# A change to a kernel

A Trainium2 kernel in Tile. Each change is traced through the code before it is run; then its result is given, and at the end why.

## The inputs

From the reference program:

~~~python
D_MODEL = 2048
BATCH = 1
SEQ = 256
DEPTH = 1
DEC_BATCH = 1
DEC_SEQ = 32
PAST_LEN = 256
CHUNK = 64
MIX_WIDTH = D_MODEL // 2
SB_HEADS = 8
SB_HEAD_DIM = MIX_WIDTH // SB_HEADS
SB_BLOCK = 128
LRU_WIDTH = MIX_WIDTH
LRU_BLOCKS = 8
LRU_BLOCK_DIM = LRU_WIDTH // LRU_BLOCKS
LRU_CONV = 4
LRU_C = 8.0
SSD_INNER = MIX_WIDTH
SSD_HEAD_DIM = 64
SSD_HEADS = SSD_INNER // SSD_HEAD_DIM
SSD_GROUPS = 2
SSD_STATE = 128
SSD_CONV = 4
SSD_CONV_DIM = SSD_INNER + 2 * SSD_GROUPS * SSD_STATE
N_BRANCH = 3
N_MEM = 256
XA_HEADS = 4
XA_HEAD_DIM = D_MODEL // XA_HEADS
D_FF = 5632
FFN_CONV = 3
NORM_EPS = 1e-6
IN_SIZES = (MIX_WIDTH, MIX_WIDTH, MIX_WIDTH, LRU_WIDTH, LRU_WIDTH, SSD_INNER, SSD_CONV_DIM, SSD_HEADS, N_BRANCH * D_MODEL)
IN_COLS = sum(IN_SIZES)
IN_SPLITS = tuple(int(s) for s in np.cumsum(IN_SIZES)[:-1])
kernel_name = 'hybrid_stickbreak_rglru_ssd_streaming_step'
~~~

The reference program's inputs, by name, type and shape:

~~~text
x_prompt: float32 [1, 256, 2048]
x_sample: float32 [1, 32, 2048]
mem_prompt: float32 [1, 256, 2048]
cache_sb_k: float32 [1, 1, 256, 8, 128]
cache_sb_v: float32 [1, 1, 256, 8, 128]
cache_mem_k: float32 [1, 1, 256, 4, 512]
cache_mem_v: float32 [1, 1, 256, 4, 512]
state_lru_conv: float32 [1, 1, 3, 1024]
state_lru_h: float32 [1, 1, 1024]
state_ssd_conv: float32 [1, 1, 3, 1536]
state_ssd: float32 [1, 1, 16, 64, 128]
state_ffn_conv: float32 [1, 1, 2, 11264]
norm_mix: float32 [1, 2048]
w_in: float32 [1, 2048, 13840]
lru_conv_w: float32 [1, 4, 1024]
lru_conv_b: float32 [1, 1024]
lru_wa: float32 [1, 8, 128, 128]
lru_ba: float32 [1, 1024]
lru_wx: float32 [1, 8, 128, 128]
lru_bx: float32 [1, 1024]
lru_lam: float32 [1, 1024]
ssd_conv_w: float32 [1, 4, 1536]
ssd_conv_b: float32 [1, 1536]
ssd_dt_bias: float32 [1, 16]
ssd_a_log: float32 [1, 16]
ssd_d: float32 [1, 16]
ssd_norm: float32 [1, 1024]
w_branch: float32 [1, 3, 1024, 2048]
w_out: float32 [1, 2048, 2048]
norm_xattn: float32 [1, 2048]
norm_mem: float32 [1, 2048]
w_xq: float32 [1, 2048, 2048]
w_xk: float32 [1, 2048, 2048]
w_xv: float32 [1, 2048, 2048]
w_xo: float32 [1, 2048, 2048]
norm_ffn: float32 [1, 2048]
w_up: float32 [1, 2048, 11264]
ffn_conv_w: float32 [1, 3, 11264]
ffn_conv_b: float32 [1, 11264]
w_down: float32 [1, 5632, 2048]
norm_final: float32 [2048]
~~~

## The kernel

This version passes the check below. Parts that the changes do not touch are left out, as marked.

~~~python
from contextlib import ExitStack
import concourse.bass as bass
import concourse.tile as tile
from concourse import mybir
from concourse._compat import with_exitstack
F32 = mybir.dt.float32
F32R = mybir.dt.float32r
F16 = mybir.dt.float16
BF16 = mybir.dt.bfloat16
I32 = mybir.dt.int32
AF = mybir.ActivationFunctionType
ALU = mybir.AluOpType
AX = mybir.AxisListType
P = 128
NP_ = 256
NS_ = 32
T = NP_ + NS_
D = 2048
KD = D // P
MIXK = 8
DFF = 5632
NFF = DFF // P
EPS = 1e-6
NEG = -1e30
LNEXP_SET = 6
_COLS = {}
# ... lines 27 to 35 left out
NPAR = _n
_OUTS = (
# ... lines 38 to 42 left out
RG_ENDS = (3, 7)
NRAW, NWH, NT, NU, NS, NSD = 5, 6, 55, 66, 13, 3
R_IN, R_UP = 9, 6
SLOT = 12
FED = 5
SCALE_BITS = (77 + 127) << 23
UNSCALE_BITS = (127 - 77) << 23
HALF_EXP = 0x7F800000
class Op:
    def __init__(self, n):
        self.h, self.l, self.inv = [None] * n, [None] * n, None
class Unit:
    def __init__(self, done, banks=1):
        self.done = done
        self.banks = banks
        self.ps = self.inv = self.inv2 = self.both = None
class Item:
    def __init__(self, mode, srcs, segs, op=None, more=0, needs=(), pre=None, group=None, run=None, both=False):
        self.mode, self.srcs, self.segs, self.op, self.more, self.both = mode, srcs, segs, op, more, both
        self.needs, self.pre, self.group, self.run = needs, pre, group, run
        self.n = sum(x.shape[1] for x in srcs)
        self.mms = 24 if mode != "s" and group else 3 * self.n // P
        self.raw = self.h = self.l = self.sq = self.scale = self.inv = None
class Group:
    def __init__(self, n):
        self.n, self.got, self.sq, self.scale, self.inv = n, 0, None, None, None
class Ready:
    def __init__(self, h, l, n):
        self.h, self.l, self.n = h, l, n
    def __call__(self):
        return self
    @property
    def over(self):
        return None not in self.h[:self.n] and None not in self.l[:self.n]
class Step:
    def __init__(self, gen):
        self.gen, self.over, self.wait = gen, False, 0
    def step(self):
        if self.wait:
            self.wait -= 1
        elif not self.over:
            try:
                self.wait = (next(self.gen) or 1) - 1
            except StopIteration:
                self.over = True
@with_exitstack
def encoder_step(ctx: ExitStack, tc: tile.TileContext, A):
    nc = tc.nc
    const = ctx.enter_context(tc.tile_pool(name="const", bufs=1))
    wr_p = ctx.enter_context(tc.tile_pool(name="wr", bufs=NRAW))
    wh_p = ctx.enter_context(tc.tile_pool(name="wh", bufs=NWH))
    t_p = ctx.enter_context(tc.tile_pool(name="t", bufs=NT))
    u_p = ctx.enter_context(tc.tile_pool(name="u", bufs=NU))
    s_p = ctx.enter_context(tc.tile_pool(name="s", bufs=NS))
    q_p = ctx.enter_context(tc.tile_pool(name="q", bufs=48))
    gsq_p = ctx.enter_context(tc.tile_pool(name="gsq", bufs=4))
    mm_p = ctx.enter_context(tc.tile_pool(name="mm", bufs=7 - NSD, space=bass.MemoryType.PSUM))
    z_p = ctx.enter_context(tc.tile_pool(name="z", bufs=1, space=bass.MemoryType.PSUM))
    sd_p = ctx.enter_context(tc.tile_pool(name="sd", bufs=NSD, space=bass.MemoryType.PSUM))
    count = [0]
    def nm(x):
        count[0] += 1
        return f"{x}{count[0]}"
    def tt(dtype=F32, name="t"):
        return t_p.tile([P, T], dtype, tag="t", name=nm(name))
    def ut(name):
        return u_p.tile([P, T], F16, tag="u", name=nm(name))
    def small(name, n=1, dtype=F32):
        return q_p.tile([P, n], dtype, tag="q", name=nm(name))
    def st(name="s", dtype=F32):
        return s_p.tile([P, 512], dtype, tag="s", name=nm(name))
    live = {"sd": 0, "mm": 0}
    def sd():
        live["sd"] += 1
        return sd_p.tile([P, 512], F32, tag="sd", name=nm("sd"))
    def room(n=1):
        while live["sd"] + n > NSD:
            yield
    def free(n=1):
        live["sd"] -= n
    V, G, PE = nc.vector, nc.gpsimd, nc.tensor
    def act(out, in_, f, **kw):
        return nc.scalar.activation(out, in_, f, **kw)
    def load_lnexp():
        return nc.scalar.add_instruction(mybir.InstLoadActFuncSet(
            name=nc.get_next_instruction_name(), act_func_set_id=LNEXP_SET, ins=[], outs=[],
            engine=mybir.EngineType.Activation))
    def mm3(out, a, ca, b, cb, start, stop):
        mm(out, a[0][:, ca], b[0][:, cb], start, False)
        mm(out, a[0][:, ca], b[1][:, cb], False, False)
        mm(out, a[1][:, ca], b[0][:, cb], False, stop)
    def log1p(out, e, u):
        V.tensor_scalar(u, e, 1.0, None, ALU.add)
        act(out, u, AF.Ln)
        stt(u, u, -1.0, e, ALU.add, ALU.subtract)
        V.tensor_tensor(out, out, u, ALU.subtract)
    def mm(out, lhsT, rhs, start, stop):
        PE.matmul(out, lhsT, rhs, start=start, stop=stop, skip_group_check=True)
    def stt(out, a, s, b, op0, op1):
        V.scalar_tensor_tensor(out, a, s, b, op0, op1)
    def load(dst, src):
        nc.sync.dma_start(dst, src)
    def f32(x):
        return x.bitcast(F32)
    gmix = const.tile([P, 16], F32, name="gmix")
    par = const.tile([P, NPAR], F32, name="par")
    def pc(name, i=0, n=1):
        o, _ = _COLS[name]
        return par[:, o + i:o + i + n]
    eps = const.tile([P, 1], F32, name="eps")
    one = const.tile([P, 1], F32, name="one")
    tiny = const.tile([P, 1], F32, name="tiny")
    ones = const.tile([P, P], F32, name="ones")
    nones = const.tile([P, P], F32, name="nones")
    ntri = const.tile([P, P], F32R, name="ntri")
    ident = const.tile([P, P], F32, name="ident")
    bones = const.tile([P, P], BF16, name="bones")
    junk = const.tile([P, 2048], BF16, name="junk")
# ... lines 161 to 171 left out
    def sum_squares(src, out, n):
        with nc.allow_low_precision(reason="the exponent of the sum is what counts"):
            act(junk[:, 0:n], src, AF.Square, accum_out=out)
    def total_mm(ps, sq, n):
        if n > 1:
            b = small("sum", 2, BF16)
            with nc.allow_low_precision(reason="the exponent of the sum is what counts"):
                V.tensor_reduce(b[:, 0:1], sq, AX.X, ALU.add)
            sq = b[:, 0:1]
        mm(ps[:, 0:1], bones, sq, True, True)
    def total_e(ps):
        e = small("e", 1, I32)
        V.tensor_scalar(e, ps[:, 0:1].bitcast(I32), 1, HALF_EXP, ALU.logical_shift_right, ALU.bitwise_and)
        return e
# ... lines 186 to 199 left out
    def scale_of(e, less=0):
        s = small("scale", 1, I32)
        act(s, e, AF.Copy, scale=-1.0, bias=float(SCALE_BITS - (less << 23)))
        return s.bitcast(F32)
    def unscale_of(e, more=0):
        s = small("inv", 1, I32)
        G.tensor_scalar(s, e, float(UNSCALE_BITS + (more << 23)), None, ALU.add)
        return s.bitcast(F32)
    def split_high16(y, n=T, scale=None):
        h = ut("h")
        if scale is None:
            act(h[:, 0:n], y, AF.Copy)
        else:
            act(h[:, 0:n], y, AF.Copy, scale=scale)
        return h
    def split_low16(h, y, n=T, scale=None):
        l = ut("l")
        if scale is None:
            V.tensor_sub(l[:, 0:n], y, h[:, 0:n])
        else:
            stt(l[:, 0:n], y, scale, h[:, 0:n], ALU.mult, ALU.subtract)
        return l
    def split_tiles(op, make, count, pace=1, n=T):
        late = []
        for i in range(0, count, pace):
            now = []
            for k in range(i, min(i + pace, count)):
                y, scale = make(k)
                now.append((k, y, scale, split_high16(y, n, scale)))
            for k, y, scale, h in late:
                op.l[k] = split_low16(h, y, n, scale)
# ... lines 231 to 236 left out
    def split_op(op, ys, sq, pace=1):
        e = yield from total(sq, len(ys))
        scale, op.inv = scale_of(e), unscale_of(e)
        yield
        yield from split_tiles(op, lambda i: (ys[i][:, 0:T], scale), len(ys), pace)
    items = []
    raw_at, sq_at, sc_at, split_at = [0], [0], [0], [0]
    def fetch_w():
        it = items[raw_at[0]]
        if it.pre:
            it.pre()
        it.raw = wr_p.tile([P, 2048], F32, tag="wr", name=nm("wr"))
        at = 0
        for x in it.srcs:
            w = x.shape[1]
            load(it.raw[:, at:at + w], x)
            at += w
        raw_at[0] += 1
    def square_w():
        it = items[sq_at[0]]
        sq_at[0] += 1
        if it.mode == "r" or (it.mode == "h" and it.group):
            return
        g = it.group
        if g and g.sq is None:
            g.sq = gsq_p.tile([P, 4], BF16, tag="gsq", name=nm("gsq"))
        it.sq = g.sq[:, g.got:g.got + 1] if g else small("sq", 2, BF16)[:, 0:1]
        sum_squares(it.raw[:, 0:it.n], it.sq, it.n)
        if g:
            g.got += 1
    def scale_mm(spare):
        it = items[sc_at[0]]
        sc_at[0] += 1
        g = it.group
        it.z = None
        if it.mode == "h" and not (g and g.scale is not None):
            it.z = spare if spare is not None else z_p.tile([P, 512], F32, tag="z", name=nm("z"))
            total_mm(it.z, g.sq if g else it.sq, g.n if g else 1)
        return it
    def scale_e(it):
        if it.z is not None:
            it.e = total_e(it.z)
    def scale_w(it):
        g = it.group
        if it.z is not None:
            it.scale, it.inv = scale_of(it.e), unscale_of(it.e, it.more)
            if g:
                g.scale, g.inv = it.scale, it.inv
        elif it.mode == "h":
            it.scale, it.inv = g.scale, g.inv
    def high_on_dve(i):
        if i < i_ssd or i_br[2] < i < i_xk - 10 or i_xq < i < i_ffn:
            return i % 2 == 0
        if i < i_br[2]:
            return i % 3 == 0
        if i < i_xk + 2:
            return False
        return i % 3 == 0
    def split_high():
# ... lines 296 to 298 left out
        if it.mode == "r":
            it.h = wh_p.tile([P, 1024], F32R, tag="wh", name=nm("wh"))
            act(it.h[:, 0:n], it.raw[:, 0:n], AF.Copy)
        elif it.mode == "h":
            it.h = wh_p.tile([P, 2048], F16, tag="wh", name=nm("wh"))
# ... lines 304 to 308 left out
    def split_low(it):
        n = it.n
        if it.mode == "r":
            it.l = wh_p.tile([P, 1024], F32R, tag="wh", name=nm("wl"))
            V.tensor_sub(it.l[:, 0:n], it.raw[:, 0:n], f32(it.h)[:, 0:n])
        elif it.mode == "h":
            it.l = wh_p.tile([P, 2048], F16, tag="wh", name=nm("wl"))
            stt(it.l[:, 0:n], it.raw[:, 0:n], it.scale, it.h[:, 0:n], ALU.mult, ALU.subtract)
        it.raw = None
    def split_w():
        split_low(split_high())
    def ahead(i, n):
        j = i
        while n and j < len(items) - 1:
            j += 1
            n -= items[j].mode != "s"
        return j + 1
    def stream(i):
        high = []
        def p0():
            for it in scales:
                scale_e(it)
            for it in scales:
                scale_w(it)
            scales.clear()
        def p1():
            while split_at[0] < ahead(i, 2):
                high.append(split_high())
        def p2():
            for it in high:
                split_low(it)
            while raw_at[0] < ahead(i, NRAW + 1):
                fetch_w()
            while sq_at[0] < ahead(i, 4):
                square_w()
        def p3():
            u, _, _, last = items[i].segs[-1]
            spare = u.ps[0][:, 400:401] if last and u.banks == 1 else None
            while sc_at[0] < ahead(i, 3):
                scales.append(scale_mm(spare))
        return p0, p1, p2, p3
    scales = []
    side = []
    def spawn(gen, first=False):
        s = Step(gen)
        if first:
            side.insert(0, s)
        else:
            side.append(s)
        return s
    def tick():
        for s in list(side):
            s.step()
            if s.over:
                side.remove(s)
    def finish(get):
        while not (get() and get().over):
            tick()
    def run_now(gen):
        for _ in gen:
            pass
    def products(it, inv):
        for u, go, first, last in it.segs:
            if first:
                while live["mm"] + u.banks > 7 - NSD:
                    tick()
                live["mm"] += u.banks
                u.ps = [mm_p.tile([P, 512], F32, tag="mm", name=nm("mm")) for _ in range(u.banks)]
# ... lines 377 to 383 left out
    def free_mm(u):
        live["mm"] -= u.banks
    def run_items(lo, hi):
        for i in range(lo, hi):
# ... lines 388 to 397 left out
            if it.run:
                it.run(inv)
            calls, at = products(it, inv), 0
            ns = 4 if it.group else max(1, round(it.mms / SLOT))
            for k in range(ns):
                while at < it.mms * (k + 1) // ns:
                    next(calls)
                    at += 1
                for p in parts[4 * k // ns:4 * (k + 1) // ns]:
                    p()
# ... lines 408 to 411 left out
        def go(it):
            ps = u.ps[0][:, 0:n]
            for k in range(nk):
                h, l = it.h[:, col + k * P:col + (k + 1) * P], it.l[:, col + k * P:col + (k + 1) * P]
                a, b = xh[k0 + k][:, 0:n], xl[k0 + k][:, 0:n]
                mm(ps, h, a, first and k == 0, False)
                yield
                mm(ps, h, b, False, False)
                yield
                mm(ps, l, a, False, last and k == nk - 1)
                yield
        return u, go, first, last
    def add_r(srcs, xh, xl, done, n=T, needs=(), pre=None):
        u = Unit(done)
        k0 = 0
        for c, x in enumerate(srcs):
            nk = x.shape[1] // P
            items.append(Item("r", [x], [still(u, xh, xl, n, k0, nk, 0, c == 0, c == len(srcs) - 1)],
                              needs=needs[c:c + 1], pre=pre if c == len(srcs) - 1 else None))
            k0 += nk
    def add_unit(srcs, op, done, n=T, needs=(), pre=None, more=0, both=False):
        u = Unit(done)
        nk = sum(x.shape[1] for x in srcs) // P
        items.append(Item("h", srcs, [still(u, op.h, op.l, n, 0, nk, 0, True, True)], op, more, needs, pre, both=both))
    def add_units(srcs, op, dones, n=T, needs=(), pre=None, more=0, run=None, both=True):
        segs, col = [], 0
        for x, done in zip(srcs, dones):
            segs.append(still(Unit(done), op.h, op.l, n, 0, x.shape[1] // P, col, True, True))
            col += x.shape[1]
        items.append(Item("h", srcs, segs, op, more, needs, pre, run=run, both=both))
    def ev(u, out, ts=slice(0, T)):
        ps = u.ps[0][:, ts]
        if u.inv is None:
            V.tensor_tensor(out, ps, S[:, ts], ALU.mult)
        else:
            V.tensor_scalar(out, ps, u.inv[:, 0:1], u.inv2[:, 0:1], ALU.mult, ALU.mult)
    def ev_add(u, h):
        stt(h, u.ps[0][:, 0:T], u.both[:, 0:1], h, ALU.mult, ALU.add)
    def norm_scale(sq, out, dim, n=T, more=()):
        yield from room()
        ps = sd()
        mm(ps[:, 0:n], ones, sq[:, 0:n], True, not more)
        for q in more:
            mm(ps[:, 0:n], ones, q[:, 0:n], False, q is more[-1])
        yield from norm_rest(ps, out, dim, n)
    def norm_rest(ps, out, dim, n=T):
        v, tmp = tt()[:, 0:n], tt()[:, 0:n]
        out = out[:, 0:n]
        V.tensor_scalar(v, ps[:, 0:n], 1.0 / dim, EPS, ALU.mult, ALU.add)
        act(out, ps[:, 0:n], AF.Ln, scale=1.0 / dim, bias=eps[:, 0:1])
        free()
        act(out, out, AF.Exp, scale=-0.5)
        yield
        V.tensor_tensor(tmp, out, out, ALU.mult)
        stt(tmp, tmp, -0.5, v, ALU.mult, ALU.mult)
        stt(out, tmp, 1.5, out, ALU.add, ALU.mult)
    def add_square(accum, src, first, n=T):
        if first:
            act(accum[:, 0:n], src, AF.Square)
        else:
            q = tt()
            act(q[:, 0:n], src, AF.Square)
            G.tensor_tensor(accum[:, 0:n], accum[:, 0:n], q[:, 0:n], ALU.add)
    def split_scaled(x, g, n=T):
        h, l = tt(F32R, "xh"), tt(F32R, "xl")
        act(h[:, 0:n], x, AF.Copy, scale=g)
        stt(l[:, 0:n], x, g, f32(h)[:, 0:n], ALU.mult, ALU.subtract)
        return h, l
    def split_plain(x, n=T):
        h, l = tt(F32R, "xh"), tt(F32R, "xl")
        act(h[:, 0:n], x, AF.Copy)
        V.tensor_sub(l[:, 0:n], x, f32(h)[:, 0:n])
        return h, l
    def split_wide(x):
        h, l = st("sh", F32R), st("sl", F32R)
        act(h, x, AF.Copy)
        V.tensor_sub(l, x, f32(h))
        return h, l
    S = const.tile([P, T], F32, name="S")
# ... lines 491 to 494 left out
    def branch_out(n, i, src, dst=None):
        if dst is not None:
            act(dst, src, AF.Copy)
        oy[n][i] = src if dst is None else dst
        sum_squares(src, osq[n][:, i:i + 1], T)
    sb = {}
    negm = st("negm")
    def make_sb_masks():
        G.memset(negm[:, 0:480], 0.0)
        for a, n, base in ((0, 256, 0), (320, 128, 0), (448, 32, 96)):
            G.affine_select(out=negm[:, a:a + n], in_=negm[:, a:a + n], pattern=[[1, n]], compare_op=ALU.is_gt,
                            fill=NEG, base=base, channel_multiplier=-1)
        G.affine_select(out=negm[:, 448:480], in_=negm[:, 448:480], pattern=[[0, 32]], compare_op=ALU.is_ge,
                        fill=NEG, base=-96, channel_multiplier=1)
        tri = tt()
        G.memset(tri[:, 0:P], -1.0)
        G.affine_select(out=tri[:, 0:P], in_=tri[:, 0:P], pattern=[[-1, P]], compare_op=ALU.is_ge, fill=0.0, base=0,
                        channel_multiplier=1)
        V.tensor_copy(ntri, tri[:, 0:P])
    def sb_evac(kind, h):
        def done(u):
            while "S" not in sb:
                yield
            x = tt(name=kind)
            ev(u, x[:, 0:T])
            free_mm(u)
            sb[kind, h] = x
            if kind != "q":
                load(A["kt" if kind == "k" else "vt"][h], x[:, 0:T])
            if kind == "v":
                sb["g", h] = spawn(sb_head(h))
            yield
        return done
    def sb_cache(h):
        def pre():
            kc, vc = tt(name="kc"), tt(name="vc")
            load(kc[:, 0:256], A["ckt"][h])
            load(vc[:, 0:256], A["cv"][h])
            sb["kc", h], sb["vc", h] = kc, vc
        return pre
    def sb_head(h):
        q, k, v = sb.pop(("q", h)), sb.pop(("k", h)), sb.pop(("v", h))
        kc, vc = sb.pop(("kc", h)), sb.pop(("vc", h))
        yield FED
        yield from room(2)
# ... lines 540 to 549 left out
        W = slice(0, 480)
# ... lines 551 to 588 left out
    def taps(name, i):
        n, w = {"lcw": (4, 8), "scw": (4, 12), "fcw": (3, 88)}[name]
        return pc(name, 0, n * w).rearrange("p (n i) -> p n i", i=w)[:, :, i]
    def make_hist(hist, w, s, b, n, k):
        w = pc(w, 0, n * k).rearrange("p (n i) -> p n i", i=k)
        s = pc(s, 0, (n - 1) * k).rearrange("p (i h) -> p i h", h=n - 1)
        tmp = tt()
        for t in range(n - 1):
            for d in range(t + 1, n):
                G.tensor_tensor(tmp[:, 0:k], w[:, n - 1 - d, :], s[:, :, n - 1 + t - d], ALU.mult)
                G.tensor_tensor(hist[:, :, t], tmp[:, 0:k], pc(b, 0, k) if d == t + 1 else hist[:, :, t], ALU.add)
# ... lines 600 to 628 left out
    def silu_half(ch):
        th = tt(name="th")
        act(th[:, 0:T], ch[:, 0:T], AF.Tanh)
        yield
        stt(ch[:, 0:T], th[:, 0:T], 1.0, ch[:, 0:T], ALU.add, ALU.mult)
    lcv = const.tile([P, 8, 2, 3], F32, name="lcv")
    lh = const.tile([P, 8, 2], F32, name="lh")
    lp_c = const.tile([P, 8], F32, name="lp_c")
    lp_m2c = const.tile([P, 8], F32, name="lp_m2c")
    lp_ba = const.tile([P, 8], F32, name="lp_ba")
    lp_bx = const.tile([P, 8], F32, name="lp_bx")
    rg = {}
    hist_l = const.tile([P, 8, 3], F32, name="hist_l")
    def make_rg_params():
        make_hist(hist_l, "lcw", "lcs", "lcb", 4, 8)
        lam = pc("lam", 0, 8)
        V.scalar_tensor_tensor(lp_c, lam, -1.0, lam, ALU.mult, ALU.min)
        act(lp_ba, lp_c, AF.Exp)
        log1p(lp_c, lp_ba, lp_bx)
        V.tensor_scalar(lp_m2c, lam, -1.0, 0.0, ALU.mult, ALU.max)
        V.tensor_add(lp_c, lp_c, lp_m2c)
        V.tensor_scalar(lp_m2c, lp_c, -4.0, None, ALU.mult)
        V.tensor_scalar(lp_c, lp_c, 2.0, None, ALU.mult)
        V.tensor_scalar(lp_ba, pc("lba", 0, 8), 0.5, None, ALU.mult)
        V.tensor_scalar(lp_bx, pc("lbx", 0, 8), 0.5, None, ALU.mult)
    def rg_lx(j):
        def done(u):
            rg["xc", j] = yield from conv(u, 4, taps("lcw", j), pc("lcb", j), hist_l[:, j], lcv[:, j])
        return done
    def rg_pre(j):
        def pre():
            w = tt(name="rgw")
            load(w[:, 0:256], A["lwax"][j])
            rg["w", j] = w
        return pre
    def rg_lg(j):
        def done(u):
            g, q = tt(name="lg"), tt()
            ev(u, g[:, 0:T])
            free_mm(u)
            yield
            act(q[:, 0:T], g[:, 0:T], AF.Square)
            yield
            V.tensor_scalar(q[:, 0:T], q[:, 0:T], 0.044715, 1.0, ALU.mult, ALU.add)
            V.tensor_tensor(q[:, 0:T], q[:, 0:T], g[:, 0:T], ALU.mult)
            rg["lg", j], rg["q", j] = g, q
            if j in RG_ENDS:
                rg["g", j] = spawn(rg_group(j))
        return done
    def rg_group(last):
        C = slice(0, T)
# ... lines 680 to 682 left out
        for j in js:
            xc, w = rg.pop(("xc", j)), rg.pop(("w", j))
            g, q = rg.pop(("lg", j)), rg.pop(("q", j))
            yield from room(2)
            rp, ip = sd(), sd()
# ... lines 688 to 729 left out
    scv = const.tile([P, 12, 2, 3], F32, name="scv")
    hist_s = const.tile([P, 12, 3], F32, name="hist_s")
    row16 = const.tile([P, 16], F32R, name="row16")
    pair8 = const.tile([P, 8], F32, name="pair8")
    par2 = const.tile([P, 2], F32, name="par2")
    side2 = const.tile([P, P], F32, name="side2")
    ss = {}
    def make_ssd_params():
# ... lines 738 to 740 left out
        a = const.tile([P, 1], F32, name="ssa")
# ... lines 742 to 756 left out
    def ssd_dt(u):
        x = tt(name="dt")
        ev(u, x[:, 0:T])
        free_mm(u)
        ss["gdt"] = spawn(ssd_dt_gen(x))
    def ssd_dt_gen(x):
        C = slice(0, T)
# ... lines 764 to 801 left out
        for i in range(2):
            d = tt(name="dxT")
            V.tensor_copy(d[:, 0:48].rearrange("p (j k e) -> p k j e", k=3, e=2),
                          ps[:, 48 + 48 * i:96 + 48 * i].rearrange("p (k j e) -> p k j e", k=3, e=2))
            dx.append(d)
        free()
        ch, cl = split_plain(cum[:, C])
# ... lines 809 to 821 left out
    def ssd_conv(i, then):
        def done(u):
            then((yield from conv(u, 4, taps("scw", i), pc("scb", i), hist_s[:, i], scv[:, i])))
        return done
    def ssd_b(g):
        def then(x):
            ss["B"] = x
        return then
    def ssd_c(g):
        def then(x):
            ss["gbc"] = spawn(ssd_bc_gen(g, ss.pop("B"), x))
        return then
    def ssd_bc_gen(g, b, c):
# ... lines 835 to 852 left out
    def ssd_x(j):
        def then(x):
            ss["x", j] = x
        return then
    def ssd_pre(j):
        def pre():
            h0, h0t = tt(name="h0"), tt(name="h0t")
            load(h0[:, 0:128], A["sh0"][j])
            load(h0t[:, 0:128], A["sh0t"][j])
            ss["h0", j], ss["h0t", j] = h0, h0t
        return pre
    def ssd_z(j):
        def done(u):
            z = tt(name="z")
            ev(u, z[:, 0:T])
            free_mm(u)
            ss["g", j] = spawn(ssd_pair(j, z, (ss["gdt"], ss["gbc"])))
        return done
    def ssd_pair(j, z, deps):
        for d in deps:
            while not d.over:
                yield
        C = slice(0, T)
        g = j // 4
        x = ss.pop(("x", j))
        h0, h0t = ss.pop(("h0", j)), ss.pop(("h0t", j))
        bt, cb, c = ss["bt", g], ss["cb", g], ss["c", g]
        cum, ct = ss["cum"], ss["cumT"]
# ... lines 881 to 889 left out
        for hh in range(2):
# ... lines 891 to 904 left out
            V.tensor_tensor(e[:, 0:416], e[:, 0:416], cb[:, 0:416], ALU.mult)
            ms.append(e)
        yield from room()
        xp = sd()
# ... lines 909 to 952 left out
        if j % 4 == 3:
            sc = tt(name="ssS")
            while not all(("yg", i) in ss for i in range(4 * g, 4 * g + 4)):
                yield
            yield FED
            yield from norm_scale(ss.pop(("acc", g)), sc, 512)
            yield
            for i in range(4 * g, 4 * g + 4):
                y = ss.pop(("yg", i))
                stt(y[:, C], y[:, C], pc("sgn", i), sc[:, C], ALU.mult, ALU.mult)
                yield
# ... lines 964 to 968 left out
    C = slice(0, T)
    def gate_evac(j):
        def done(u):
            g = tt(name="gate")
            act(g[:, C], u.ps[0][:, C], AF.Tanh, scale=u.both[:, 0:1])
            free_mm(u)
            gate[j] = g
            gate["n"] = gate.get("n", 0) + 1
            if gate["n"] == 3 * KD:
                gate["last gate"] = True
        return done
    def branch_evac(n, j):
        def done(u):
            g = gate.pop(j)
            if n == 0:
                merged[j] = g
# ... lines 985 to 1000 left out
    def x_again(j):
        def pre():
            xre[j] = tt(name="xre")
            load(xre[j][:, C], A["xt"][j])
        return pre
    def normed_later(j, h, key, name, op, parts=False):
# ... lines 1007 to 1020 left out
        if last:
            yield
            yield from norm_scale(norm.pop("acc"), S, D, more=[last])
            xa[key] = spawn(split_normed(op, [t[:, C] for t in hres], name, S))
    def out_evac(j):
        def done(u):
            h = xre.pop(j)
            ev_add(u, h[:, C])
            free_mm(u)
# ... lines 1030 to 1061 left out
    def gains(name, src):
        sq, g = small("gsum", 2, BF16), const.tile([P, 16], F32, name="s" + name)
        sum_squares(src, sq[:, 0:1], 16)
        e = yield from total(sq[:, 0:1], 1)
        s = scale_of(e, 6)
        V.tensor_scalar(g, src, s[:, 0:1], None, ALU.mult)
        gain[name] = (g, unscale_of(e, 6))
    def split_normed(op, xs, name, scale, n=T):
        while name not in gain:
            yield
        g, op.inv = gain[name]
        def make(i):
            y = tt()
            stt(y[:, 0:n], xs[i], g[:, i:i + 1], scale[:, 0:n], ALU.mult, ALU.mult)
            return y[:, 0:n], None
        yield from split_tiles(op, make, len(xs), 1, n)
# ... lines 1078 to 1080 left out
    Sm = const.tile([P, NP_], F32, name="Sm")
    def mem_gen():
        a = tt(name="macc")
        M = slice(0, NP_)
        def fetched(j):
            r = tt(name="mraw")
            load(r[:, M], A["memt"][j])
            return r
        raws = [fetched(j) for j in range(2)]
        yield 4
        for j in range(KD):
            if j + 2 < KD:
                raws.append(fetched(j + 2))
            add_square(a, raws[j][:, M], j == 0, NP_)
            raws[j] = None
# ... lines 1096 to 1101 left out
        for j in range(KD):
            if j + 2 < KD:
                raws.append(fetched(j + 2))
            r = raws[j]
            raws[j] = None
            while j == KD // 2 and "last gate" not in gate:
                yield
            stt(r[:, M], r[:, M], g[:, j:j + 1], Sm, ALU.mult, ALU.mult)
# ... lines 1110 to 1118 left out
    XS = 512 ** -0.5
    def xq_evac(j):
        def done(u):
            q = tt(name="qx")
            stt(q[:, C], u.ps[0][:, C], u.both, S, ALU.mult, ALU.mult)
            free_mm(u)
            qx[j] = q
        return done
    def mk_evac(j):
        def done(u):
            m = tt(name="mk")
            ev(u, m[:, 0:NP_], slice(0, NP_))
            free_mm(u)
            load(A["mk"][j], m[:, 0:NP_])
            xa["mk", j] = m
            if j % 4 == 3:
                xa["sc", j // 4] = spawn(score_gen(j // 4))
        return done
    def mv_evac(h):
        def done(u):
            while h and not (("av", h - 1) in xa and xa["av", h - 1].over):
                yield
            for i, ps in enumerate(u.ps):
                m = st("mv")
                act(m, ps, AF.Copy, scale=u.both[:, 0:1])
                load(A["mv"][h, i], m)
                yield
                xa["mv", h, i] = split_wide(m)
            free_mm(u)
            xa["av", h] = spawn(av_gen(h))
# ... lines 1149 to 1162 left out
    def sample_gen():
        while qx[0] is None:
            yield
        def fetch(h):
            out = []
            for i in range(2):
                k = st("cmk")
                load(k, A["cmkt"][h, i])
                out.append(k)
            return out
        nxt = fetch(0)
        tp = None
        for h in range(4):
            ck = nxt
            while qx[4 * h + 3] is None:
                yield
            yield FED
# ... lines 1180 to 1195 left out
        for mt in range(2):
            PE.transpose(sp[:, mt * 128:(mt + 1) * 128], s1[:, mt * 128:(mt + 1) * 128], ident)
        yield
        yield from softmax_rows(sp, e, 1)
        yield FED
        yield from room()
        pp = sd()
        for mt in range(2):
            PE.transpose(pp[:, mt * 128:(mt + 1) * 128], e[:, mt * 128:(mt + 1) * 128], ident)
        yield
        act(s1[:, 0:256], pp[:, 0:256], AF.Copy)
        free()
        xa["ps"] = s1
    def score_gen(h):
        while qx[4 * h + 3] is None or (h and ("av", h - 1) not in xa):
            yield
        qs, ks = [], []
        for k in range(4):
            qs.append(split_plain(qx[4 * h + k][:, 0:256], 256))
            yield
            ks.append(split_plain(xa.pop(("mk", 4 * h + k))[:, 0:NP_], NP_))
            yield
        yield FED
        yield from room()
        sp = sd()
        for lt in range(2):
            for k in range(4):
                mm3(sp[:, lt * 256:(lt + 1) * 256], qs[k], slice(lt * 128, (lt + 1) * 128),
                    ks[k], slice(0, 256), k == 0, k == 3)
            yield
        qs = ks = None
        e = st("prob")
        yield from softmax_rows(sp, e, 2)
        yield FED
        yield from room()
        pp = sd()
        for mt in range(2):
            for lt in range(2):
                PE.transpose(pp[:, mt * 256 + lt * 128:mt * 256 + lt * 128 + 128],
                             e[:, lt * 256 + mt * 128:lt * 256 + mt * 128 + 128], ident)
        yield
        xa["pt", h] = split_wide(pp)
        free()
    def av_gen(h):
        for d in [xa["sc", h], xa["smp"]] + ([xa["av", h - 1]] if h % 2 else []):
            while not d.over:
                yield
        pt, psm = xa.pop(("pt", h)), xa["ps"]
        mv = [xa.pop(("mv", h, i)) for i in range(2)]
        cv = [st("cmv") for _ in range(2)]
        for i in range(2):
            load(cv[i], A["cmv"][h, i])
        yield 3
        for dt in range(4):
            yield from room()
            op = sd()
            d = slice(dt * 128, dt * 128 + 128)
            for mt in range(2):
                mm3(op[:, 0:256], mv[mt], d, pt, slice(mt * 256, (mt + 1) * 256), mt == 0, mt == 1)
            for mt in range(2):
                mm(op[:, 256:288], cv[mt][:, d], psm[:, mt * 128 + h * 32:mt * 128 + h * 32 + 32], mt == 0, mt == 1)
            yield
            i = 4 * h + dt
            oxy[i] = tt(name="ox")
            act(oxy[i][:, C], op[:, C], AF.Copy)
            sum_squares(op[:, C], oxsq[i // 8][:, i % 8:i % 8 + 1], T)
            free()
            yield
        if h % 2:
            yield from split_op(op_ox[h // 2], oxy[4 * h - 4:4 * h + 4], oxsq[h // 2])
    def xo_evac(j, half):
        def done(u):
            h = hres[j]
            ev_add(u, h[:, C])
            free_mm(u)
            if half == 0:
                return
            yield
            yield from normed_later(j, h[:, C], "f", "g_ffn", op_f, True)
        return done
    fcv = const.tile([P, 2 * NFF, 2, 2], F32, name="fcv")
    hist_f = const.tile([P, 2 * NFF, 2], F32, name="hist_f")
    ff = {}
    blocks = [(b * 8, min(8, NFF - b * 8)) for b in range((NFF + 7) // 8)]
    op_fa = [Op(n) for _, n in blocks]
    fay, fsq = [None] * NFF, {}
    def make_ffn_params():
        for c in [pc("fcw", i * 88, NFF) for i in range(3)] + [pc("fcb", 0, NFF)]:
            G.tensor_scalar(c, c, 0.5, 1.0, ALU.mult, ALU.mult)
        make_hist(hist_f, "fcw", "fcs", "fcb", 3, 2 * NFF)
    def ffn_conv(u, i):
        return conv(u, 3, taps("fcw", i), pc("fcb", i), hist_f[:, i], fcv[:, i])
    def up_g(j):
        def done(u):
            x = yield from ffn_conv(u, j)
            yield
            th = tt()
            act(th[:, C], x[:, C], AF.Tanh)
            yield
            stt(x[:, C], th[:, C], 1.0, x[:, C], ALU.add, ALU.mult)
            ff[j] = x
        return done
    def up_v(j):
        def done(u):
            x = yield from ffn_conv(u, NFF + j)
            g = ff.pop(j)
            V.tensor_tensor(g[:, C], g[:, C], x[:, C], ALU.mult)
            yield
            b = j // 8
            j0, n = blocks[b]
            if j == j0:
                fsq[b] = small("fsq", n, BF16)
            sum_squares(g[:, C], fsq[b][:, j - j0:j - j0 + 1], T)
            fay[j] = g
            if j == j0 + n - 1:
                yield
                ff["g", b].gen = split_op(op_fa[b], fay[j0:j0 + n], fsq[b])
                side.append(ff["g", b])
        return done
    YGROUPS = ((0, 1), (1, 2), (2, 4), (4, 7), (7, 10), (10, 13), (13, 16))
    def ytiles(j):
        return next(g for g in YGROUPS if g[0] <= j < g[1])
    def down_evac(j, last):
        def done(u):
            h = hres[j]
            ev_add(u, h[:, C])
            free_mm(u)
            if not last:
                return
            if j == 0:
                norm["acc"] = tt(name="acc")
            if j == KD - 1:
                norm["last"] = tt()
                act(norm["last"][:, C], h[:, C], AF.Square)
            else:
                add_square(norm["acc"], h[:, C], j == 0)
            y0, y1 = ytiles(j)
            if j == y0:
                norm["y"] = wr_p.tile([P, 1024], F32, tag="wr", name=nm("y")) if y1 - y0 > 1 else tt(name="y")
            y = norm["y"][:, (j - y0) * T:(j - y0 + 1) * T]
            act(y, h[:, C], AF.Copy, scale=pc("g_fin", j))
            hres[j] = (norm["y"], y)
        return done
    win = lambda i: [A["w_in"][i, c] for c in range(2)]
    two = lambda name, j: [A[name][j, c] for c in range(2)]
    n_in = [0]
    def w_in(i, done, pre=None, more=0, both=False):
        n_in[0] += 1
        if n_in[0] <= R_IN:
            srcs = win(i)
            if n_in[0] <= 3:
                srcs = [srcs[0][:, 0:512], srcs[0][:, 512:1024], srcs[1]]
            add_r(srcs, xh, xl, done, pre=pre)
        else:
            add_unit(win(i), op_x, done, pre=pre, more=more, both=both, needs=[lambda: xa.get("x")] if n_in[0] == R_IN + 1 else ())
    for h in range(8):
        for n, kind in enumerate("qkv"):
            w_in(8 * n + h, sb_evac(kind, h), pre=sb_cache(h) if kind == "v" else None)
    items[0:9] = [items[i] for i in (0, 3, 1, 4, 6, 7, 2, 5, 8)]
    i_rg = len(items)
    for j in range(8):
        w_in(24 + j, rg_lx(j), pre=rg_pre(j))
        w_in(32 + j, rg_lg(j))
    heavy = items[i_rg:]
    del items[i_rg:]
    def split_branch(n, gens):
        def go():
            for g in gens:
                while not (g() and g().over):
                    yield
            yield from split_op(op_o[n], oy[n], osq[n])
        return spawn(go())
    def gates(n, js):
        for i in js:
            w_in(61 + 16 * n + i, gate_evac(i), more=-1, both=True)
    def branch_phase(n):
        if n == 2:
            gates(n, range(KD))
        for j in range(0, KD, 2):
            if n < 2:
                gates(n, (j, j + 1))
            add_units([A["w_br"][n, i, 0] for i in (j, j + 1)], op_o[n], [branch_evac(n, i) for i in (j, j + 1)],
                      needs=[lambda: xa.get(("o", n))] if j == 0 else ())
    at = len(items)
    w_in(60, ssd_dt)
    for g in range(2):
        w_in(56 + g, ssd_conv(8 + g, ssd_b(g)))
        w_in(58 + g, ssd_conv(10 + g, ssd_c(g)))
        for j in range(4 * g, 4 * g + 4):
            w_in(48 + j, ssd_conv(j, ssd_x(j)), pre=ssd_pre(j))
            w_in(40 + j, ssd_z(j))
    heavy += items[at:]
    del items[at:]
    branch_phase(0)
    branch_phase(1)
    light = items[at:]
    del items[at:]
    lead = 8
    i_ssd = at + 32 - lead
    first_br1 = light[24]
    items += heavy[:lead]
    del heavy[:lead]
    while heavy or light:
        for part in (heavy, light):
            if part:
                items.append(part.pop(0))
    i_br = [at, items.index(first_br1), len(items)]
    branch_phase(2)
    def xk(js):
        for j in js:
            add_unit(two("w_xk", j), op_mem, mk_evac(j), n=NP_, needs=[lambda: mem_step.get("g")] if j == 0 else ())
    def mv_mm(u, k0, first, last):
        def go(it):
            for k in range(4):
                for mt, ps in enumerate(u.ps):
                    a, b = [x[k0 + k][:, mt * 128:(mt + 1) * 128] for x in (op_mem.h, op_mem.l)]
                    h, l = it.h[:, k * 512:(k + 1) * 512], it.l[:, k * 512:(k + 1) * 512]
                    mm(ps, a, h, first and k == 0, False)
                    yield
                    mm(ps, a, l, False, False)
                    yield
                    mm(ps, b, h, False, last and k == 3)
                    yield
        return u, go, first, last
    def xv(h):
        u = Unit(mv_evac(h), 2)
        for c in range(4):
            items.append(Item("h", [A["w_xv"][h, 2 * c + i] for i in range(2)], [mv_mm(u, 4 * c, c == 0, c == 3)],
                              op_mem, group=groups[h], both=c == 3))
    groups = [Group(4) for _ in range(4)]
    i_xk = len(items)
    xk(range(0, 6))
    i_out = len(items)
    for j in range(KD):
        add_unit(two("w_out", j), op_m, out_evac(j), pre=x_again(j), more=-1, both=True,
                 needs=[lambda: xa.get("m")] if j == 0 else ())
    xk(range(6, 8))
    xv(0)
    i_xq = len(items)
    for j in range(KD):
        add_unit(two("w_xq", j), op_h, xq_evac(j), needs=[lambda: xa.get("h")] if j == 0 else (), both=True)
    first = [items[i] for i in (i_rg, i_ssd, i_xk, i_xq)]
    first_br = [items[i] for i in i_br]
    at = 60
    for h in range(4):
        for c in range(4):
            items.insert(at, Item("s", [A["w_xv"][h, 2 * c + i] for i in range(2)], (), group=groups[h]))
            at += 4
    i_rg, i_ssd, i_xk, i_xq = [items.index(x) for x in first]
    i_br = [items.index(x) for x in first_br]
    i_mem = len(items)
    mem_step = {}
    for h in range(1, 4):
        if h > 1:
            xk(range(4 * h, 4 * h + 4))
        xv(h)
    i_xo = len(items)
    def xo(js, half, needs=()):
        add_units([A["w_xo"][j, half] for j in js], op_ox[half], [xo_evac(j, half) for j in js], needs=needs)
    av = lambda h: [lambda: xa.get(("av", h))]
    for half in range(2):
        for j in range(0, KD, 2):
            xo((j, j + 1), half, av(2 * half + 1) if j == 0 else ())
    def up(b):
        j0, n = blocks[b]
        for j in range(j0, j0 + n):
            for i, done in ((j, up_g(j)), (NFF + j, up_v(j))):
                if 2 * j < R_UP:
                    add_r(two("w_up", i), hh_, hl_, done, needs=[Ready(hh_, hl_, 8 * c + 8) for c in range(2)])
                else:
                    add_unit(two("w_up", i), op_f, done, needs=[lambda: xa.get("f")] if 2 * j == R_UP and i == j else ())
    def down(b):
        n = blocks[b][1]
        w = 16 // n
        for j in range(0, KD, w):
            js = range(j, j + w)
            add_units([A["w_dn"][i, b] if n == 8 else A["w_dl"][i] for i in js], op_fa[b],
                      [down_evac(i, b == len(blocks) - 1) for i in js], needs=[lambda: ff["g", b]] if j == 0 else ())
    i_ffn = len(items)
    up(0)
    for b in range(1, len(blocks)):
        up(b)
        down(b - 1)
    i_last = len(items)
    down(len(blocks) - 1)
    def fetch_x(ks):
        for k in ks:
            load(xin[k][:, C], A["xt"][k])
    def split_x(ks):
        for k in ks:
            xh[k], xl[k] = split_scaled(xin[k][:, C], gmix[:, k:k + 1])
    E = mybir.EngineType
    ctx.enter_context(tc.manual_schedule(engines={E.PE, E.Activation, E.DVE, E.Pool}))
    load_lnexp()
    for b in range(len(blocks)):
        ff["g", b] = Step(None)
    fetch_w()
    load(gmix, A["par"][:, 0:16])
    fetch_x(range(0, 4))
    fetch_w()
    fetch_x(range(4, 6))
    fetch_w()
    fetch_x(range(6, 8))
    fetch_w()
    fetch_w()
    fetch_x(range(8, 16))
    load(par, A["par"])
    sq_at[0] = sc_at[0] = 4
    split_w()
    split_x(range(0, 4))
    split_w()
    split_x(range(4, 6))
    split_w()
    split_x(range(6, 8))
    split_w()
    make_sb_masks()
    run_items(0, 2)
    split_x(range(8, 12))
    run_items(2, 4)
    split_x(range(12, 16))
    acc2 = tt(name="acc")
    for k in range(KD):
        if k in (4, 8):
            run_items(k // 4 + 3, k // 4 + 4)
        q = (acc, acc2)[k] if k < 2 else tt()
        act(q[:, C], xin[k][:, C], AF.Square)
        if k > 1:
            a = (acc, acc2)[k % 2]
            (G, V)[k % 2].tensor_tensor(a[:, C], a[:, C], q[:, C], ALU.add)
    spawn(gains("g_mix", gmix))
    def first_norm(a, b):
        yield 2
        yield from norm_scale(a, S, D, more=[b])
        sb["S"] = True
    spawn(first_norm(acc, acc2), True)
    acc2 = None
    run_items(6, 8)
    xs = [t[:, C] for t in xin]
    xa["x"] = spawn(split_normed(op_x, xs, "g_mix", S))
    xin = xs = None
    run_items(8, i_rg - 8)
    make_rg_params()
    xa["o", 0] = split_branch(0, [lambda h=h: sb.get(("g", h)) for h in range(8)])
    run_items(i_rg - 8, i_ssd - 8)
    make_ssd_params()
    for n in ("g_x", "g_mem", "g_ffn"):
        spawn(gains(n, pc(n, 0, 16)))
    run_items(i_ssd - 8, i_br[1] - 20)
    xa["o", 1] = split_branch(1, [lambda j=j: rg.get(("g", j)) for j in RG_ENDS])
    run_items(i_br[1] - 20, i_br[2])
    xa["o", 2] = split_branch(2, [lambda j=j: ss.get(("g", j)) for j in range(8)])
    mem_step["g"] = spawn(mem_gen())
    run_items(i_br[2], i_xk)
    def merged_split():
        while gate.get("merged", 0) < KD:
            yield
        yield from split_op(op_m, merged, msq, 2)
    xa["m"] = spawn(merged_split())
    run_items(i_xk, i_xq)
    xa["smp"] = spawn(sample_gen())
    make_ffn_params()
    run_items(i_xq, i_last)
    while side:
        tick()
    load_lnexp()
    run_items(i_last, len(items))
    while side:
        tick()
    load(A["lcv"], lcv)
    load(A["lh"], lh)
    load(A["scv"], scv)
    load(A["fcv"], fcv)
    run_now(norm_scale(norm.pop("acc"), S, D, more=[norm.pop("last")]))
    for j in range(KD):
        V.tensor_tensor(hres[j][1], hres[j][1], S, ALU.mult)
        j0, j1 = ytiles(j)
        if j + 1 == j1:
            load(A["y"][j0:j + 1].rearrange("j p t -> p j t"),
                 hres[j][0][:, 0:(j + 1 - j0) * T].rearrange("p (j t) -> p j t", t=T))
def kernel(**inputs):
    import numpy as _np
    import concourse.bacc as _bacc
    import concourse.tile as _tile
    from concourse import mybir as _mybir
    from concourse.bass_utils import run_bass_kernel_spmd as _run
    x = {k: _np.asarray(v) for k, v in inputs.items()}
    f = _np.float32
    def tiles(w):
        k, m = w.shape
        return w.reshape(k // 1024, 8, 128, m // 128, 128).transpose(3, 0, 2, 1, 4).reshape(m // 128, k // 1024, 128, 1024)
    def feat(v):
        v = v.reshape(-1, v.shape[-1])
        return v.reshape(v.shape[0], -1, 128).transpose(2, 1, 0)
    def cols(v):
        v = v.reshape(-1, v.shape[-1])
        return v.reshape(v.shape[0], -1, 128).transpose(2, 0, 1).reshape(128, -1)
    def head_pad(v):
        out = _np.zeros((128, 1), f)
        out[0:16, 0] = v.reshape(-1)
        return out
    w_in = x["w_in"][0]
    dt_pad = _np.zeros((D, 128), f)
# ... lines 1598 to 1636 left out
    A = {}
    for name, a in arrays.items():
        A[name] = nc.dram_tensor(f"in_{name}", a.shape, _mybir.dt.from_np(a.dtype), kind="ExternalInput").ap()
    for name, shape in _OUTS:
        A[name] = nc.dram_tensor(f"out_{name}", shape, F32, kind="ExternalOutput").ap()
# ... lines 1642 to 1648 left out
    def conv(v):
        n = v.shape[1]
        return [v[:, :, g].transpose(2, 1, 0).reshape(-1, n * 128) for g in range(2)]
# ... lines 1652 to 1655 left out
    def out(v):
        return _np.ascontiguousarray(v)
# ... lines 1658 to 1669 left out
~~~

## The check

Each version is built for the chip and then run in the instruction-level simulator with its race detector on. The run must end, and the outputs must be finite and agree with the reference within bounds. A version can fail by a data race, a semaphore race, a deadlock, NaN or inf, wrong values, a read of memory that it has not written, or a refusal by the build. The simulator fills memory that was never written with NaN and refuses most reads of bytes that still belong to an earlier tile. Tile gives a tile its slot at its first write; tiles of one tag take their slots in the order in which the code first writes them, while other ready work may be reordered; a deadlock over slots is found when the kernel is built.

## Change 1, to the kernel above

~~~diff
--- before.py
+++ after.py
@@ -1393,8 +1393,15 @@
     lead = 8
     i_ssd = at + 32 - lead
     first_br1 = light[24]
-    items += heavy[:lead]
-    del heavy[:lead]
+    early = items[at - 2 * lead + 2:]
+    i_rg = at - 2 * lead + 4
+    del items[at - 2 * lead + 2:]
+    while early:
+        items += early[:2]
+        del early[:2]
+        items.append(heavy.pop(0))
+    items += heavy[:4]
+    del heavy[:4]
     while heavy or light:
         for part in (heavy, light):
             if part:
~~~

### Trace

1. The diff has one hunk. The single block of `lead` heavy items placed after the head items is replaced. `early = items[at - 2 * lead + 2:]` is cut off and put back in pairs, each pair followed by one `heavy` item, and then four more heavy items follow. `i_rg` is recomputed; `i_ssd` keeps its formula. No tile, tag, shape or instruction is added. What moves is the order of items, and with it the t, u, wr, wh, mm and sd lifetimes and the place of `make_rg_params()`.

2. Head item count. `R_IN` is 9. The first three `w_in` calls give 3 items each (9), the next six give 2 each (12), and the other fifteen give 1 each. So `at` = 36. `heavy` is 16 RG items plus 1 + 2*(4 + 16)/2 = 21 SSD items, 37 in all. `light` is 2*(16 + 8) = 48.

3. New layout. 36 - 16 + 2 = 22, so `early` is items 22 to 35, 14 items, an even number. First trip: items 22, 23, then heavy[0] at 24. Middle trip (fourth): 31, 32, then heavy[3] at 33. Last: 40, 41, then heavy[6] at 42. `heavy[:4]` then fills 43 to 46. Nothing is lost or doubled: 22 + 21 + 4 = 47, with 26 heavy items left.

4. Does `i_rg` name the first RG item? 36 - 16 + 4 = 24, which is heavy[0]. `items.index` then keeps it at 24, since the "s" items start at 60.

5. Is `i_ssd` stale? It is 36 + 32 - 8 = 60. Before, heavy[16] (`ssd_dt`) sat at 44 + 16 = 60; now it sits at 47 + 10 = 57. Item 60 is a light item, moved to 61 by the first insert. `make_ssd_params()` therefore runs before item 53, ahead of 57, so `hist_s` and the other parameters are written before their reads. The stale value costs only slack. In `high_on_dve` it merely picks an engine.

6. Does an h item run before `op_x` exists? The tenth `w_in` call is item 21 and carries `needs=[lambda: xa.get("x")]`. It stays at 21, ahead of every moved item. `xa["x"]` is spawned after `run_items(6, 8)`, and `run_items(8, i_rg - 8)` is now `run_items(8, 16)`, still a forward range.

7. `make_rg_params()` now runs at 16 and is read first by the evacuation of item 24. `par` is loaded during startup. `hist_l`, `lp_c` and `lp_ba` are const tiles. Its order before `rg_lx(0)` holds.

8. Can its `tmp = tt()` starve at 16? `xh` and `xl` hold 32 of 55 t slots until item 20. The `xin` tiles drain while `split_normed` runs, and must all be split by item 21. Even with several left, two heads' q, k, v and caches add about 10. The new demand is one short-lived tile. Head temporaries and the tick spacing are left out, so an exact total cannot be formed.

9. RG tiles alongside heads: each j holds xc, w, lg and q until `rg_group`, which starts when j = 3 ends at heavy[7], item 43. That is 16 tiles, the same group size as before. Heads 3 to 7 contribute five tiles each while waiting, and the `oy[0]` results of all heads up to 8. With two heads live: 16 + 8 + 10 = 34, plus conv and head scratch. The lifetime is longer, yet the heads arrive at a slower rate, so fewer wait together. `rg_pre(0)` fetches about six items early, at 18, when no later head cache is being added in its stead. Tight, but no cycle shows in printed lines.

10. PSUM: `products` ticks until `live["mm"]` permits, and `rg_group` uses `room(2)` under `NSD` = 3. Ordinary heads already overlapped RG work after item 36. The internals of `sb_head` and `rg_group` are left out.

11. Branch needs. light[0] is at 48 and the first `add_units` with `xa.get(("o", 0))` at 52; `split_branch(0)` is spawned at 16 and copes with absent heads through `sb.get`. The last head item is 41. light[24] moves from 93 to 96 before the inserts, and `i_br[1]` follows by index. The second RG group ends at heavy[15], item 55, well ahead of phase 1. `i_br[0]` = 36 marks another item now, but the printed code reads only `i_br[1]` and `i_br[2]`.

12. The SSD order dt, B, C, x, z is kept inside `heavy`, so `ss.pop("B")` and the `ss["gdt"]` reads find their entries. "v" still follows q and k of its head in `early`, so `sb.pop` finds all.

13. Weighing: indices, needs and parameter order hold. The riskiest new access is the early `tmp` and RG tiles in tag t beside `xh` and `xl`; item 21's need on `xa["x"]` and the last `xh` use at item 20 bound it. A slot deadlock is the remaining risk; a pass is forecast.

Verdict before the run: it passes the check (chance of passing: 74 in 100).

### Result

The version passed the check. It also gave the right result on a Trainium2 chip.

## Why change 1 passed

A near version read memory that it had not written, or went out of bounds:

~~~text
RuntimeError: Attempt to read data for sbuf tensor hist_l_137 (id: 45) accessed memory that's uninitialized
~~~

From that version to this one:

~~~diff
--- before.py
+++ after.py
@@ -1395,4 +1395,5 @@
     first_br1 = light[24]
     early = items[at - 2 * lead + 2:]
+    i_rg = at - 2 * lead + 4
     del items[at - 2 * lead + 2:]
     while early:
~~~

The easiest break is the split point for the RG setup. `make_rg_params()` runs after `run_items(8, i_rg - 8)` and writes `hist_l` through `make_hist`. The evacuation `rg_lx(0)` passes `hist_l[:, 0]` to `conv`. The first RG item now stands at 22 + 2 = 24. The line `i_rg = at - 2 * lead + 4` gives 36 - 16 + 4 = 24, and `items.index` keeps it, since the "s" inserts start at 60. The setup is therefore written after item 15, ahead of item 24.

The near version lacks exactly that line, so `i_rg` stays 36. That names `heavy[4]`, and the setup would come after item 27, later than `rg_lx(0)`'s item. Its message names `hist_l_137` as uninitialized; the reader is likely the first `conv`, which the message does not name. Before the change, `i_rg` = 36 was itself the first RG item, with eight items of lead.

`i_ssd` keeps its old formula and is safe: the setup runs after item 52 and `ssd_dt` is item 57. The deciding rule comes from the code and the message: parameters must be written earlier in program order than their first reader.

The trace in hindsight. The forecast was right. Steps 4 and 7 decided it: `i_rg` is 24 and the setup at 16 precedes the first `hist_l` reader. Step 5 correctly cleared the stale `i_ssd`.

Step 11 is false in "the printed code reads only `i_br[1]` and `i_br[2]`": `first_br = [items[i] for i in i_br]` also reads `i_br[0]`, which is harmless, as index 36 exists.

Steps 8, 9 and 10 rested on left-out lines and estimates of live tiles. The passing build and chip run settle their doubt about a slot deadlock, not the exact tile counts.

To carry over. When items are interleaved earlier in a software-ordered list, recompute every saved index that places a setup routine, and check that the setup still precedes the first item whose evacuation reads its tiles.
